# A change to a kernel

A Trainium2 kernel in Tile. Each change is traced through the code before it is run; then its result is given, and at the end why.

## The inputs

From the reference program:

~~~python
D_MODEL = 1024
BATCH = 1
SEQ = 512
DEPTH = 1
DEC_BATCH = 8
DEC_SEQ = 1
PAST_LEN = 4096
PAGE_SIZE = 128
MIX_WIDTH = D_MODEL
N_HEADS = 8
QK_NOPE = 64
QK_ROPE = 32
V_DIM = 64
MLA_WIDTH = N_HEADS * V_DIM
Q_RANK = D_MODEL // 4
KV_RANK = D_MODEL // 8
CHUNK = 128
N_CG = 8
CG_WIDTH = MIX_WIDTH - MLA_WIDTH
CG_DIM = CG_WIDTH // N_CG
D_FF = 2816
CONV_W = 3
PLE_DIM = 256
ROPE_THETA = 10000.0
EPS = 1e-6
Q_BLOCK = 128
SCALE = (QK_NOPE + QK_ROPE) ** -0.5
OFF_KV = Q_RANK
OFF_KR = Q_RANK + KV_RANK
OFF_U = OFF_KR + QK_ROPE
OFF_V = OFF_U + CG_WIDTH
IN_WIDTH = OFF_V + CG_WIDTH
kernel_name = 'hybrid_mla_chunkmlp_convffn_ple_step'
~~~

The reference program's inputs, by name, type and shape:

~~~text
x_prompt: float32 [1, 512, 1024]
x_sample: float32 [8, 1, 1024]
cache_ckv: float32 [1, 320, 128, 128]
cache_krope: float32 [1, 320, 128, 32]
state_conv: float32 [1, 8, 2, 5632]
page_table: int32 [8, 32]
p_prompt: float32 [1, 1, 512, 256]
p_sample: float32 [1, 8, 1, 256]
attn_norm_w: float32 [1, 1024]
w_in: float32 [1, 1024, 1440]
q_norm_w: float32 [1, 256]
w_uq: float32 [1, 256, 768]
q_nope_norm_w: float32 [1, 64]
q_rope_norm_w: float32 [1, 32]
kv_norm_w: float32 [1, 128]
k_rope_norm_w: float32 [1, 32]
w_uk: float32 [1, 128, 8, 64]
k_nope_norm_w: float32 [1, 64]
w_uv: float32 [1, 128, 8, 64]
w_s: float32 [1, 8, 128, 128]
b_s: float32 [1, 8, 128]
w_o: float32 [1, 1024, 1024]
ffn_norm_w: float32 [1, 1024]
w_ff_in: float32 [1, 1024, 5632]
conv_w: float32 [1, 3, 5632]
conv_b: float32 [1, 5632]
w_ff_out: float32 [1, 2816, 1024]
ple_norm_w: float32 [1, 1024]
w_ple_gate: float32 [1, 1024, 1024]
w_ple_proj: float32 [1, 256, 1024]
ple_post_norm_w: float32 [1, 1024]
~~~

## The kernel

This version passes the check below. Parts that the changes do not touch are left out, as marked.

~~~python
from contextlib import ExitStack
import concourse.bass as bass
import concourse.tile as tile
from concourse import mybir, bass_isa
from concourse._compat import with_exitstack
F32 = mybir.dt.float32
F32R = mybir.dt.float32r
BF16 = mybir.dt.bfloat16
I32 = mybir.dt.int32
U32 = mybir.dt.uint32
AF = mybir.ActivationFunctionType
ALU = mybir.AluOpType
AX = mybir.AxisListType
PSUM = bass.MemoryType.PSUM
D = 1024
T = 512
B = 8
NT = T + B
HT = NT // 2
H = 8
DN = 64
DR = 32
DQ = DN + DR
R = 128
NPG = 32
NPOOL = 320
PAGE = 128
CGW = 512
# ... lines 29 to 37 stand in the diff
NAT = 8
@with_exitstack
def trunk_step(ctx: ExitStack, tc: tile.TileContext, I, O):
    nc = tc.nc
    cp = ctx.enter_context(tc.tile_pool(name="cp", bufs=1))
    up = ctx.enter_context(tc.tile_pool(name="up", bufs=1))
# ... lines 44 to 46 left out
    def nm(s):
        uid[0] += 1
        return f"{s}_{uid[0]}"
    def U(dt=F32):
        return up.tile([128, 1040], dt, tag="U", name=nm("u"), bufs=NU)
    def W(dt=F32):
        return up.tile([128, 1024], dt, tag="W", name=nm("w"), bufs=NW)
    def WR(dt=F32):
        return up.tile([128, 1024], dt, tag="WR", name=nm("wr"), bufs=NWR)
    def G(dt=F32):
# ... lines 57 to 62 stand in the diff
        return cp.tile(shape, dt, tag=name, name=name)
    def mm():
        return pmm.tile([128, 2, 512], F32, tag="mm", name=nm("mm"))
    def ms():
        return pms.tile([128, 512], F32, tag="ms", name=nm("ms"))
    def u3(t, a, b):
        return t[:, 0:a * b].rearrange("p (a b) -> p a b", a=a)
    def pair(n, dt=F32):
# ... lines 71 to 77 stand in the diff
        off[0] += n
        return cst[:, off[0] - n:off[0]]
    g_ff, g_pl, g_po, g_q = take(8), take(8), take(8), take(2)
    g_kv, g_kr, g_qr = take(128), take(32), take(32)
    pid = take(1)
    g_qn, g_kn = take(1), take(1)
    rope_t = take(320).rearrange("p (t f) -> p t f", t=5)
    ident = take(128)
    trilT = take(128)
# ... lines 87 to 97 stand in the diff
    for i, n in enumerate((256, 128, 32)):
        nc.vector.memset(c3[:, i:i + 1], n ** -0.5)
    def sub(dl, src, dh, eng="v"):
        (nc.vector if eng == "v" else nc.gpsimd).tensor_sub(dl, src, dh.bitcast(F32))
    def split(dh, dl, src, scale=None, h="a", l="v"):
        if h == "a":
            if scale is None:
                nc.scalar.copy(dh, src)
            else:
                nc.scalar.activation(dh, src, AF.Copy, scale=scale)
        else:
            nc.vector.tensor_copy(dh, src)
        if scale is None:
            sub(dl, src, dh, l)
        else:
            nc.vector.scalar_tensor_tensor(dl, src, scale, dh.bitcast(F32), op0=ALU.mult, op1=ALU.subtract)
    def mm3(out, lh, ll, rh, rl, start, stop):
        nc.tensor.matmul(out, lh, rh, start=start, stop=False)
        nc.tensor.matmul(out, lh, rl, start=False, stop=False)
        nc.tensor.matmul(out, ll, rh, start=False, stop=stop)
    def newton(out, var, y0, t):
        nc.vector.scalar_tensor_tensor(t, var, -0.5, t, op0=ALU.mult, op1=ALU.mult)
        nc.vector.scalar_tensor_tensor(out, t, 1.5, y0, op0=ALU.add, op1=ALU.mult)
    def rsqrt_big(out, var, y0, t):
        nc.scalar.activation(y0, var, AF.Ln)
        nc.scalar.activation(y0, y0, AF.Exp, scale=-0.5)
        nc.scalar.activation(t, y0, AF.Square)
        newton(out, var, y0, t)
    def rsqrt_small(out, var, y, t):
        nc.vector.tensor_scalar(y.bitcast(I32), var.bitcast(I32), 1, None, op0=ALU.arith_shift_right)
        nc.vector.tensor_scalar(y.bitcast(I32), y.bitcast(I32), -1.0, float(0x5F3759DF), op0=ALU.mult, op1=ALU.add)
        for i in range(3):
            nc.vector.tensor_mul(t, y, y)
            newton(out if i == 2 else y, var, y, t)
    wunits = []
    wtiles = []
    def wq_add(src, w, l="v", scale=None):
        wunits.append((src, w, l, scale))
        return len(wunits) - 1
    def wget(i, ahead=3):
        while len(wtiles) < min(i + 1 + ahead, len(wunits)):
            src, w, l, scale = wunits[len(wtiles)]
            raw = WR()
            nc.sync.dma_start(raw[:, 0:w], src)
            wh, wl = W(F32R), W(F32R)
            for a, b, sc in scale or [(0, w, None)]:
                split(wh[:, a:b], wl[:, a:b], raw[:, a:b], scale=sc, l=l)
            wtiles.append((wh, wl))
# ... lines 146 to 153 stand in the diff
        def add(self, src):
            q = G()
            nc.scalar.activation(q, src, AF.Square)
            if self.acc is None:
                self.acc = q
            else:
                nc.vector.tensor_add(self.acc, self.acc, q)
        def finish(self, out):
            var, y0, t = G(), G(), G()
            for b in range(2):
                bs = slice(b * HT, (b + 1) * HT)
                ps = ms()
                nc.tensor.matmul(ps[:, 0:HT], ones, self.acc[:, bs], start=True, stop=True)
                nc.vector.tensor_scalar(var[:, bs], ps[:, 0:HT], 1.0 / D, EPS, op0=ALU.mult, op1=ALU.add)
# ... lines 168 to 198 stand in the diff
    nc.vector.tensor_copy(rtok[:, 0:4], ps[:, 0:8].rearrange("p (t a) -> p t a", a=2)[:, :, 0])
    nc.vector.tensor_copy(rtok[:8, 4:5], ps[:8, 8:9])
    wget(k_uq[1], 1)
    ctok = WR()[:, 0:640].rearrange("p (t f) -> p t f", t=5)
    cnew = const([8, 128], F32, "cnew")
    krt = const([128, 5, 32], F32, "krt")
    gq96 = const([96, 1], F32, "gq96")
    nc.vector.tensor_mul(gq96, g_qn[:96], g_kn[:96])
    nc.vector.tensor_scalar(gq96, gq96, SCALE, None, op0=ALU.mult)
    nc.vector.tensor_mul(gqk8[:, 0], gqk8[:, 0], gqk8[:, 1])
    ct_h, ct_l = (up.tile([128, NT], F32R, tag="P2", name=nm("ct"), bufs=2) for _ in range(2))
    def rope_tables(dst, g):
# ... lines 211 to 257 stand in the diff
         kra[:, 160:320].rearrange(w5, t=5), kra[:, 320:480].rearrange(w5, t=5))
    for nme, src in (("ckv", ctok), ("krope", krt)):
        nc.sync.dma_start(O[nme][0:T].rearrange("(t p) f -> p t f", p=128), src[:, 0:4])
        nc.sync.dma_start(O[nme][T:NT], src[:8, 4])
    wuk32 = G()
    nc.sync.dma_start(wuk32[:, 0:512], I["w_uk"])
    wukq = []
    for s in range(2):
        th, tl = (up.tile([128, 2, 260], F32R, tag="P", name=nm("wuk"), bufs=4) for _ in range(2))
        split(th[:, :, 0:256], tl[:, :, 0:256], u3(wuk32, 2, 256))
        wukq.append((th, tl))
    wuq = [wget(k_uq[j], 0) for j in range(2)]
    def h96(t, n=128):
        return t[:n, 0:768].rearrange("p (h d) -> p h d", d=DQ)
# ... lines 272 to 283 stand in the diff
            pq = ms()
            for i in range(2):
                mm3(pq[:n, 0:384], qlat[t][:, i * 128:i * 128 + n], qlat[t][:, 256 + i * 128:256 + i * 128 + n],
# ... lines 287 to 293 stand in the diff
            nc.vector.tensor_reduce(stat[:n, t, 16 + hf * 4:20 + hf * 4], s3_[:, :, DN:DQ], axis=AX.X, op=ALU.add)
        pk = ms()
        for a in range(2):
# ... lines 297 to 320 stand in the diff
    for h in range(8):
        nc.tensor.transpose(ps[:96, h * 8:h * 8 + 8], qs_[:8, h * DQ:(h + 1) * DQ], ident[:8, :8])
    nc.vector.tensor_scalar(qgT.rearrange("p h b -> p (h b)"), ps[:96, 0:64], gq96[:, 0:1], None, op0=ALU.mult)
    nc.vector.tensor_mul(h96(ks_, 8)[:, :, 0:DN], h96(ks_, 8)[:, :, 0:DN], gqk8[:, 0:1].to_broadcast([8, 8, DN]))
    nc.vector.tensor_mul(qs_[:8, 0:768], qs_[:8, 0:768], ks_[:8, 0:768])
# ... lines 326 to 328 left out
    snall = const([128, 8, 8], F32, "snall")
# ... lines 330 to 334 left out
    ps = ms()
# ... lines 336 to 339 left out
    qbd = const([128, 8, 4, 8], F32, "qbd")
# ... lines 341 to 346 left out
    uT = [None] * 4
    for m in range(4):
        wh, wl = wget(k_u[m], 2)
        wh, wl = u3(wh, 8, 128), u3(wl, 8, 128)
        ps = mm()
# ... lines 352 to 356 left out
        uT[m] = A()
        nc.vector.tensor_mul(u3(uT[m], 2, HT), ps[:, :, 0:HT], u3(rstd_b, 2, HT))
        nc.scalar.activation(uT[m], uT[m], AF.Gelu_apprx_tanh)
    vps = [mm() for _ in range(3)]
    for j in range(4):
        wh, wl = wget(k_v[j], 2)
        for i in range(2):
            for t, (t0, n) in enumerate(TOK):
                sl = slice(t0, t0 + n)
                mm3(vps[t // 2][:n, t % 2], xh[j][:, i, sl], xl[j][:, i, sl], u3(wh, 2, 512)[:, i], u3(wl, 2, 512)[:, i],
                    j == 0 and i == 0, j == 3 and i == 1)
    wsr = WR()
    nc.sync.dma_start(wsr[:, 0:1024], I["wsT"])
# ... lines 370 to 383 stand in the diff
            nc.sync.dma_start(O["vp"], v[:, 0:512])
        if t == 4:
            nc.sync.dma_start(O["vs"], v[:8, 0:512])
            mx = G()
            m3 = mx[:8, 0:512].rearrange("p (g d) -> p g d", g=8)
            nc.vector.tensor_mul(m3, v[:8, 0:512].rearrange("p (g d) -> p g d", g=8), ws8[:, 0].unsqueeze(2).to_broadcast([8, 8, 64]))
            nc.vector.tensor_add(m3, m3, ws8[:, 1].unsqueeze(2).to_broadcast([8, 8, 64]))
# ... lines 391 to 402 stand in the diff
        for gp in range(4):
            o = ps[:, gp // 2, (gp % 2) * 256:(gp % 2) * 256 + 256]
            gs = slice(gp * 128, gp * 128 + 128)
            rs = slice(gp * 256, gp * 256 + 256)
            mm3(o, vh[:, gs], vl[:, gs], wsh[:, rs], wsl[:, rs], True, True)
        mt = G()
        mv = u3(mt, 4, 128)
        for i in range(2):
            pr = slice(64 * i, 64 * i + 64)
            for a in range(2):
                nc.vector.tensor_add(mv[pr, 2 * a:2 * a + 2],
# ... lines 414 to 422 stand in the diff
    for j in range(4):
        nc.sync.dma_start(
            ptq[32 * j:32 * j + 32], I["pt"].rearrange("a (g j) -> a j g", j=4)[:, j].to_broadcast([32, 64]))
    idx = const([128, 64], I32, "idx")
    nc.vector.tensor_scalar(idx, ptq, 32.0, pid, op0=ALU.mult, op1=ALU.add)
    page_dma = []
    pages = {}
    def s_load_group(b, g):
        if g == 0:
            sh, sl = wukq[b % 2]
            hf = "p (a h) -> p a h"
            nc.vector.tensor_copy(sh[:, :, 256:260], qtil[:, :, b].rearrange(hf, a=2))
            nc.vector.tensor_sub(sl[:, :, 256:260], qtil[:, :, b].rearrange(hf, a=2), sh[:, :, 256:260].bitcast(F32))
            pages[b] = (WR(), [])
        krT, pg = pages[b]
# ... lines 438 to 444 stand in the diff
            with ExitStack() as es:
                if pi >= 8:
# ... lines 447 to 485 stand in the diff
        nk = (qb + 1) * 128
        qs = slice(qb * 128, qb * 128 + 128)
        pS = mm()
        for c in range(2):
            (qh, ql), (kh, kl) = qk[2 * c], qk[2 * c + 1]
            s = pS[:, c, 0:nk]
            nc.tensor.matmul(s, qh[:96, qs], kh[:96, 0:nk], start=True, stop=False)
            nc.tensor.matmul(s, qh[:96, qs], kl[:96, 0:nk], start=False, stop=False)
            nc.tensor.matmul(s, ql[:96, qs], kh[:96, 0:nk], start=False, stop=False)
            nc.tensor.matmul(s[:, nk - 128:nk], identb, maskb, start=False, stop=True)
        mx, sm = S(), S()
        nc.vector.tensor_reduce(mx[:, 0:2], pS[:, :, 0:nk], axis=AX.X, op=ALU.max, negate=True)
        p3 = u3(WR(), 2, 512)
# ... lines 499 to 519 stand in the diff
        elif qb % 2:
            nb = (qb + 1) // 2
            split(u3(th, 2, 512)[:, 0:nb], u3(tl, 2, 512)[:, 0:nb], pT[:, 0:nb])
# ... lines 523 to 581 stand in the diff
        nc.vector.tensor_mul(raw, raw, ss)
        nc.vector.tensor_add(sc[:, 0:256], sc[:, 0:256], raw)
        m1, m2 = S(), S()
        nc.vector.tensor_reduce(m1[:, 0:8], sc.rearrange("p (c h) -> p h c", h=8), axis=AX.X, op=ALU.max)
        nc.gpsimd.partition_all_reduce(m2[:, 0:8], m1[:, 0:8], 128, bass_isa.ReduceOp.max)
        s3 = sc.rearrange("p (c h) -> p c h", h=8)
        nc.vector.tensor_sub(s3, s3, m2[:, 0:8].unsqueeze(1).to_broadcast([128, 33, 8]))
# ... lines 589 to 636 stand in the diff
    for gp in range(4):
        nc.tensor.matmul(ps[:, gp * 16:gp * 16 + 16], wuv32[:, gp * 128:(gp + 1) * 128],
                         olT[:, 2 * gp:2 * gp + 2].rearrange("p h b -> p (h b)"), start=True, stop=True)
    for i in range(2):
# ... lines 641 to 647 stand in the diff
        for f in range(f0, f0 + nf):
            for m in (f, NFF + f):
                k_fi[m] = wq_add(I["w_ffi"][m], 1024)
        for m in range(8):
            k_fo[th, m] = wq_add(I["w_ffo"][th][m], nf * 128)
    k_pp = [wq_add(I["w_pp"][a], 1024) for a in range(2)]
    k_pg = [wq_add(I["w_pg"][m], 1024) for m in range(8)]
    def proj(k, acts, nk, order=None):
        wh, wl = wget(k)
        wh, wl = u3(wh, nk, 128), u3(wl, nk, 128)
        ps = mm()
# ... lines 659 to 675 left out
        ps = proj(k_o[m], cat, 8, [4, 5, 6, 7, 0, 1, 2, 3])
# ... lines 677 to 698 left out
        t = up.tile([128, NT + 2], F32, tag="P", name=nm("abuf"), bufs=4)
# ... lines 700 to 704 left out
        ps = proj(k_fi[m], lambda kt: (hnh[kt // 2][:, kt % 2], hnl[kt // 2][:, kt % 2]), 8)
# ... lines 706 to 717 left out
    for th, (f0, nf) in enumerate(THIRDS):
# ... lines 719 to 725 left out
        for m in range(8):
            ps = proj(k_fo[th, m], lambda kt: (acth[kt // 2][:, kt % 2], actl[kt // 2][:, kt % 2]), nf)
            xv = x[m // 2][:, m % 2]
            nc.vector.tensor_add(halves(xv), halves(xv), ps[:, :, 0:HT])
            if th == 2:
                if m % 2 == 0:
                    hph += pair(1, F32R)
                    hpl += pair(1, F32R)
# ... lines 734 to 743 stand in the diff
    for a in range(2):
        wh, wl = wget(k_pp[a])
        wh = wh[:, 0:1024].rearrange("p (m k c) -> p m k c", m=4, k=2)
        wl = wl[:, 0:1024].rearrange("p (m k c) -> p m k c", m=4, k=2)
        for mi in range(4):
# ... lines 749 to 759 left out
    for m in range(8):
        ps = proj(k_pg[m], lambda kt: (hph[kt // 2][:, kt % 2], hpl[kt // 2][:, kt % 2]), 8)
        ev = e[m // 2][:, m % 2]
        nc.vector.scalar_tensor_tensor(ev, ev, g_po[:, m:m + 1], rse, op0=ALU.mult, op1=ALU.mult)
        sg = A()
# ... lines 765 to 769 left out
def _layout(inp):
# ... lines 771 to 774 left out
    def tiles(w):
# ... lines 776 to 796 left out
    row8 = np.zeros((128, 272), f)
    row8[:8] = np.concatenate([over(g["q_nope_norm_w"][0], 8), over(g["k_nope_norm_w"][0], 8), over(g["w_s"][0, :, 0, 0], 8),
                               over(g["b_s"][0, :, 0], 8), e8, np.where(e8 > 0, 0.0, NEG).astype(f)], 1)
    cw = np.stack([vec(g["conv_w"][0, 0]), vec(g["conv_w"][0, 1]), vec(g["conv_w"][0, 2]), vec(g["conv_b"][0])], 2)
    a["cst"] = np.concatenate(
        [vec(g["ffn_norm_w"][0]), vec(g["ple_norm_w"][0]), vec(g["ple_post_norm_w"][0]),
# ... lines 803 to 809 stand in the diff
    a["w_qkr"] = ac(w[:, 0:416].reshape(4, 2, 128, 416).transpose(0, 2, 1, 3).reshape(4, 128, 832))
    a["w_u"] = tiles(w[:, 416:928]).reshape(4, 128, 1024)
    a["w_v"] = ac(w[:, 928:1440].reshape(4, 2, 128, 512).transpose(0, 2, 1, 3).reshape(4, 128, 1024))
    a["w_uq"] = ac(g["w_uq"][0].reshape(2, 128, 2, 384).transpose(2, 1, 0, 3).reshape(2, 128, 768))
    a["w_uk"] = ac(g["w_uk"][0].reshape(128, 512))
# ... lines 815 to 833 left out
def kernel(**inputs):
# ... lines 835 to 839 left out
    I = {k: nc.dram_tensor(k, v.shape, mybir.dt.from_np(v.dtype), kind="ExternalInput").ap() for k, v in arrays.items()}
# ... lines 841 to 857 left out
~~~

## The check

Each version is built for the chip and then run in the instruction-level simulator with its race detector on. The run must end, and the outputs must be finite and agree with the reference within bounds. A version can fail by a data race, a semaphore race, a deadlock, NaN or inf, wrong values, a read of memory that it has not written, or a refusal by the build. The simulator fills memory that was never written with NaN and refuses most reads of bytes that still belong to an earlier tile. Tile gives a tile its slot at its first write; tiles of one tag take their slots in the order in which the code first writes them, while other ready work may be reordered; a deadlock over slots is found when the kernel is built.

## Change 1, to the kernel above

~~~diff
--- before.py
+++ after.py
@@ -29,9 +29,9 @@
 NFF = 22
 SCALE = float(DQ) ** -0.5
 EPS = 1e-6
-NCONST = 1373
+NCONST = 1381
 NEG = -1.0e30
-NU = 22
+NU = 20
 NW = 9
 NWR = 3
 NG = 10
@@ -57,6 +57,8 @@
         return up.tile([128, 520], dt, tag="G", name=nm("g"), bufs=NG)
     def A(dt=F32):
         return up.tile([128, 520], dt, tag="A", name=nm("a"), bufs=NAT)
+    def Q():
+        return up.tile([128, 512], F32, tag="sq", name=nm("sq"), bufs=3)
     def S(w=16, dt=F32):
         return up.tile([128, w], dt, tag=f"s{w}", name=nm("s"), bufs=10 if w == 16 else 1)
     def const(shape, dt, name):
@@ -71,7 +73,6 @@
         return [u3(U(dt), 2, NT) for _ in range(n)]
     g_at = const([128, 8], F32, "g_at")
     nc.sync.dma_start(g_at, I["g_at"])
-    x = pair(4)
     cst = const([128, NCONST], F32, "cst")
     off = [0]
     def take(n):
@@ -87,11 +88,10 @@
     maskf = take(128)
     cw = take(176).rearrange("p (m k) -> p m k", k=4)
     row8 = take(272)
+    sel = take(8)
     gqk8 = row8[:8, 0:128].rearrange("p (a d) -> p a d", a=2)
     ws8 = row8[:8, 128:144].rearrange("p (a d) -> p a d", a=2)
     eye8 = row8[:8, 144:272].rearrange("p (a d) -> p a d", a=2)
-    eps = const([128, 1], F32, "eps")
-    nc.vector.memset(eps, EPS)
     ones = const([128, 128], F32, "ones")
     nc.vector.memset(ones, 1.0)
     c3 = const([128, 3], F32, "c3")
@@ -146,8 +146,8 @@
         return wtiles[i]
     k_qkr = [wq_add(I["w_qkr"][j], 832) for j in range(4)]
     k_uq = [wq_add(I["w_uq"][j], 768, scale=[(i * 384, i * 384 + 384, g_q[:, i:i + 1]) for i in range(2)]) for j in range(2)]
-    k_u = [wq_add(I["w_u"][m], 1024) for m in range(4)]
-    k_v = [wq_add(I["w_v"][j], 1024) for j in range(4)]
+    k_u = [wq_add(I["w_u"][m], 1024, l="g") for m in range(4)]
+    k_v = [wq_add(I["w_v"][j], 1024, l="g") for j in range(4)]
     class Norm:
         def __init__(self):
             self.acc = None
@@ -168,31 +168,42 @@
             rsqrt_big(out, var, y0, t)
     nc.scalar.preload_act_table_set("natural_log_exp_and_others")
     TOK = [(0, 128), (128, 128), (256, 128), (384, 128), (512, 8)]
+    ORD = (4, 0, 1, 2, 3)
     xh, xl = [], []
     zps = [mm() for _ in range(3)]
+    n0 = Norm()
+    wz = []
+    rstd_b = const([128, NT], F32, "rstd_b")
+    rtok = const([128, 5], F32, "rtok")
+    nc.gpsimd.memset(rtok, 1.0)
+    def z_mm(t, j):
+        t0, n = TOK[t]
+        sl = slice(t0, t0 + n)
+        wh, wl = wz[j]
+        for i in range(2):
+            mm3(zps[t // 2][:n, t % 2, 0:416], xh[j][:, i, sl], xl[j][:, i, sl], u3(wh, 2, 416)[:, i], u3(wl, 2, 416)[:, i],
+                j == 0 and i == 0, j == 3 and i == 1)
     for j in range(4):
-        nc.sync.dma_start(x[j], I["xT"][j])
-        h_, l_ = u3(U(F32R), 2, NT), u3(U(F32R), 2, NT)
+        xr = u3(U(), 2, NT)
+        h_, v = pair(2, F32R)
+        if j:
+            nc.sync.dma_start(xr, I["xT"][j])
+        for i in range(2):
+            if j == 0:
+                nc.sync.dma_start(xr[:, i], I["xT"][j][:, i])
+            g = g_at[:, 2 * j + i:2 * j + i + 1]
+            nc.scalar.activation(h_[:, i], xr[:, i], AF.Copy, scale=g)
+            n0.add(xr[:, i])
+            nc.vector.scalar_tensor_tensor(v[:, i], xr[:, i], g, h_[:, i].bitcast(F32), op0=ALU.mult, op1=ALU.subtract)
         xh.append(h_)
-        xl.append(l_)
-        for i in range(2):
-            split(h_[:, i], l_[:, i], x[j][:, i], scale=g_at[:, 2 * j + i:2 * j + i + 1])
-        wh, wl = wget(k_qkr[j], 0)
+        xl.append(v)
+        wz.append(wget(k_qkr[j], 0))
         if j == 1:
             nc.sync.dma_start(cst, I["cst"])
-        for i in range(2):
-            for t, (t0, n) in enumerate(TOK):
-                sl = slice(t0, t0 + n)
-                mm3(zps[t // 2][:n, t % 2, 0:416], h_[:, i, sl], l_[:, i, sl], u3(wh, 2, 416)[:, i], u3(wl, 2, 416)[:, i],
-                    j == 0 and i == 0, j == 3 and i == 1)
-    n0 = Norm()
-    for j in range(4):
-        for i in range(2):
-            n0.add(x[j][:, i])
-    rstd_b = const([128, NT], F32, "rstd_b")
+        if j < 2:
+            for t in ORD:
+                z_mm(t, j)
     n0.finish(rstd_b)
-    rtok = const([128, 5], F32, "rtok")
-    nc.gpsimd.memset(rtok, 1.0)
     ps = ms()
     for t, (t0, n) in enumerate(TOK):
         nc.tensor.matmul(ps[:n, 2 * t:2 * t + 2], rstd_b[0:1, t0:t0 + n], ones[0:1, 0:2], start=True, stop=True)
@@ -211,47 +222,57 @@
         nc.vector.tensor_mul(dst[:, :, 0:32], rope_t[:, :, 0:32], g.unsqueeze(1).to_broadcast([128, 5, 32]))
         nc.vector.tensor_mul(dst[:, :, 32:48], rope_t[:, :, 32:48], g[:, 16:32].unsqueeze(1).to_broadcast([128, 5, 16]))
         nc.vector.tensor_mul(dst[:, :, 48:64], rope_t[:, :, 48:64], g[:, 0:16].unsqueeze(1).to_broadcast([128, 5, 16]))
-    def rope(dst, src, cos, sn, a, b):
-        nc.vector.tensor_mul(a, src, cos)
-        nc.vector.tensor_mul(b[:, :, 0:16], src[:, :, 16:32], sn[:, :, 0:16])
-        nc.vector.tensor_mul(b[:, :, 16:32], src[:, :, 0:16], sn[:, :, 16:32])
-        nc.vector.tensor_add(dst, a, b)
+    def rope(dst, src, cos, sn, a, b, eng=nc.vector):
+        eng.tensor_mul(a, src, cos)
+        eng.tensor_mul(b[:, :, 0:16], src[:, :, 16:32], sn[:, :, 0:16])
+        eng.tensor_mul(b[:, :, 16:32], src[:, :, 0:16], sn[:, :, 16:32])
+        eng.tensor_add(dst, a, b)
     rt = G()
     rt_k = rt[:, 0:320].rearrange("p (t f) -> p t f", t=5)
     rope_tables(rt_k, g_kr)
-    zr = [G() for _ in range(5)]
-    nc.gpsimd.memset(zr[4][:, 0:416], 1.0)
-    for t, (t0, n) in enumerate(TOK):
-        nc.scalar.copy(zr[t][:n, 0:416], zps[t // 2][:n, t % 2, 0:416])
-    rs3, ssq, y0, tt, comb = S(), S(), S(), S(), S()
-    junk = G()
+    zr, qlat = {}, {}
+    rs3 = S()
+    kra = G()
     def t3(s):
         return s[:, 0:15].rearrange("p (t i) -> p t i", t=5)
     nc.vector.tensor_mul(t3(rs3), rtok.unsqueeze(2).to_broadcast([128, 5, 3]), c3.unsqueeze(1).to_broadcast([128, 5, 3]))
-    for t in range(5):
-        for i, (a, b) in enumerate(((0, 256), (256, 384), (384, 416))):
-            k = t * 3 + i
-            nc.scalar.activation(junk[:, a:b], zr[t][:, a:b], AF.Square, scale=rs3[:, k:k + 1], accum_out=ssq[:, k:k + 1])
-    nc.vector.tensor_scalar(ssq[:, 0:15], ssq[:, 0:15], EPS, None, op0=ALU.add)
-    rsqrt_small(comb[:, 0:15], ssq[:, 0:15], y0[:, 0:15], tt[:, 0:15])
-    nc.vector.tensor_mul(t3(comb), t3(comb), rtok.unsqueeze(2).to_broadcast([128, 5, 3]))
-    kra = G()
-    qlat = []
-    for t, (t0, n) in enumerate(TOK):
-        k = t * 3
-        z = zr[t]
-        nc.vector.tensor_scalar(z[:, 0:256], z[:, 0:256], comb[:, k:k + 1], None, op0=ALU.mult)
-        nc.vector.scalar_tensor_tensor(ctok[:, t], z[:, 256:384], comb[:, k + 1:k + 2], g_kv, op0=ALU.mult, op1=ALU.mult)
-        nc.vector.tensor_scalar(kra[:, t * 32:t * 32 + 32], z[:, 384:416], comb[:, k + 2:k + 3], None, op0=ALU.mult)
-        pt_ = ms()
-        for i in range(2):
-            nc.tensor.transpose(pt_[:, i * 128:i * 128 + n], z[:n, i * 128:(i + 1) * 128], ident[:n, :n])
-        nc.tensor.transpose(pt_[:, 256:256 + n], ctok[:n, t], ident[:n, :n])
-        q = G(F32R)
-        qv = q[:, 0:512].rearrange("p (a i n) -> p a i n", a=2, i=2)[:, :, :, 0:n]
-        split(qv[:, 0], qv[:, 1], pt_[:, 0:256].rearrange("p (i n) -> p i n", i=2)[:, :, 0:n])
-        split(ct_h[:, t0:t0 + n], ct_l[:, t0:t0 + n], pt_[:, 256:256 + n])
-        qlat.append(q)
+    for ts_ in ((4, 0, 1), (2, 3)):
+        ssq, y0, tt, comb = S(), S(), S(), S()
+        lo, hi = (0, 15) if 4 in ts_ else (6, 12)
+        nc.gpsimd.memset(ssq, 1.0)
+        for t in ts_:
+            n = TOK[t][1]
+            for j in (2, 3):
+                z_mm(t, j)
+            zr[t] = G()
+            if t == 4:
+                nc.gpsimd.memset(zr[4][:, 0:416], 1.0)
+            z = zps[t // 2][:n, t % 2, 0:416]
+            nc.scalar.copy(zr[t][:n, 0:416], z)
+            junk = Q()
+            for i, (a, b) in enumerate(((0, 256), (256, 384), (384, 416))):
+                k = t * 3 + i
+                nc.scalar.activation(junk[:n, a:b], z[:, a:b], AF.Square, scale=rs3[:n, k:k + 1], accum_out=ssq[:n, k:k + 1])
+        nc.vector.tensor_scalar(ssq[:, lo:hi], ssq[:, lo:hi], EPS, None, op0=ALU.add)
+        rsqrt_small(comb[:, lo:hi], ssq[:, lo:hi], y0[:, lo:hi], tt[:, lo:hi])
+        nc.vector.tensor_mul(t3(comb)[:, lo // 3:hi // 3], t3(comb)[:, lo // 3:hi // 3],
+                             rtok[:, lo // 3:hi // 3].unsqueeze(2).to_broadcast([128, (hi - lo) // 3, 3]))
+        for t in ts_:
+            t0, n = TOK[t]
+            k = t * 3
+            z = zr[t]
+            nc.vector.tensor_scalar(z[:, 0:256], z[:, 0:256], comb[:, k:k + 1], None, op0=ALU.mult)
+            nc.vector.scalar_tensor_tensor(ctok[:, t], z[:, 256:384], comb[:, k + 1:k + 2], g_kv, op0=ALU.mult, op1=ALU.mult)
+            nc.vector.tensor_scalar(kra[:, t * 32:t * 32 + 32], z[:, 384:416], comb[:, k + 2:k + 3], None, op0=ALU.mult)
+            pt_ = ms()
+            for i in range(2):
+                nc.tensor.transpose(pt_[:, i * 128:i * 128 + n], z[:n, i * 128:(i + 1) * 128], ident[:n, :n])
+            nc.tensor.transpose(pt_[:, 256:256 + n], ctok[:n, t], ident[:n, :n])
+            q = G(F32R)
+            qv = q[:, 0:512].rearrange("p (a i n) -> p a i n", a=2, i=2)[:, :, :, 0:n]
+            split(qv[:, 0], qv[:, 1], pt_[:, 0:256].rearrange("p (i n) -> p i n", i=2)[:, :, 0:n])
+            split(ct_h[:, t0:t0 + n], ct_l[:, t0:t0 + n], pt_[:, 256:256 + n])
+            qlat[t] = q
     nc.gpsimd.tensor_copy(cnew, ctok[:8, 4])
     w5 = "p (t f) -> p t f"
     rope(krt, kra[:, 0:160].rearrange(w5, t=5), rt_k[:, :, 0:32], rt_k[:, :, 32:64],
@@ -272,12 +293,12 @@
     rt = G()
     rt_q = rt[:, 0:320].rearrange("p (t f) -> p t f", t=5)
     rope_tables(rt_q, g_qr)
-    qtok, ktok = [], []
+    qtok, ktok = {}, {}
     stat, rsd = const([128, 5, 24], F32, "stat"), const([128, 5, 24], F32, "rsd")
     nc.gpsimd.memset(stat, 1.0)
-    for t, (t0, n) in enumerate(TOK):
-        qtok.append(U())
-        ktok.append(U())
+    for t in ORD:
+        t0, n = TOK[t]
+        qtok[t], ktok[t] = U(), U()
         q3, k3 = h96(qtok[t], n), h96(ktok[t], n)
         for hf in range(2):
             wh, wl = wuq[hf]
@@ -287,7 +308,7 @@
                     u3(wh, 2, 384)[:, i], u3(wl, 2, 384)[:, i], i == 0, i == 1)
             hs = slice(hf * 4, hf * 4 + 4)
             nc.scalar.copy(q3[:, hs], pq[:n, 0:384].rearrange("p (h d) -> p h d", d=DQ))
-            sq = G()
+            sq = Q()
             nc.scalar.activation(sq[:n, 0:384], pq[:n, 0:384], AF.Square)
             s3_ = sq[:n, 0:384].rearrange("p (h d) -> p h d", d=DQ)
             nc.vector.tensor_reduce(stat[:n, t, hf * 4:hf * 4 + 4], s3_[:, :, 0:DN], axis=AX.X, op=ALU.add)
@@ -297,24 +318,25 @@
             mm3(pk[:n, a * 256:a * 256 + 256], ct_h[:, t0:t0 + n], ct_l[:, t0:t0 + n],
                 wukq[0][0][:, a, 0:256], wukq[0][1][:, a, 0:256], True, True)
         nc.scalar.copy(k3[:, :, 0:DN], pk[:n].rearrange("p (h d) -> p h d", d=DN))
-        sk = G()
+        sk = Q()
         nc.scalar.activation(sk[:n, 0:512], pk[:n], AF.Square)
         nc.vector.tensor_reduce(stat[:n, t, 8:16], sk[:n, 0:512].rearrange("p (h d) -> p h d", d=DN), axis=AX.X, op=ALU.add)
     nc.vector.tensor_scalar(stat[:, :, 0:16], stat[:, :, 0:16], 1.0 / DN, EPS, op0=ALU.mult, op1=ALU.add)
     nc.vector.tensor_scalar(stat[:, :, 16:24], stat[:, :, 16:24], 1.0 / DR, EPS, op0=ALU.mult, op1=ALU.add)
     yt = G()
     rsqrt_small(rsd.rearrange("p t k -> p (t k)"), stat.rearrange("p t k -> p (t k)"), yt[:, 0:120], yt[:, 120:240])
-    for t in (4, 0, 1, 2, 3):
+    for t in ORD:
         n = TOK[t][1]
+        eng = nc.gpsimd if t > 1 and t < 4 else nc.vector
         q3, k3 = h96(qtok[t], n), h96(ktok[t], n)
-        nc.vector.tensor_mul(k3[:, :, 0:DN], k3[:, :, 0:DN], rsd[:n, t, 8:16].unsqueeze(2).to_broadcast([n, 8, DN]))
-        nc.vector.tensor_copy(k3[:, :, DN:DQ], krt[:n, t:t + 1].to_broadcast([n, 8, DR]))
-        nc.vector.tensor_mul(q3[:, :, 0:DN], q3[:, :, 0:DN], rsd[:n, t, 0:8].unsqueeze(2).to_broadcast([n, 8, DN]))
-        nc.vector.tensor_mul(q3[:, :, DN:DQ], q3[:, :, DN:DQ], rsd[:n, t, 16:24].unsqueeze(2).to_broadcast([n, 8, DR]))
+        eng.tensor_mul(k3[:, :, 0:DN], k3[:, :, 0:DN], rsd[:n, t, 8:16].unsqueeze(2).to_broadcast([n, 8, DN]))
+        nc.scalar.copy(k3[:, :, DN:DQ], krt[:n, t:t + 1].to_broadcast([n, 8, DR]))
+        eng.tensor_mul(q3[:, :, 0:DN], q3[:, :, 0:DN], rsd[:n, t, 0:8].unsqueeze(2).to_broadcast([n, 8, DN]))
+        eng.tensor_mul(q3[:, :, DN:DQ], q3[:, :, DN:DQ], rsd[:n, t, 16:24].unsqueeze(2).to_broadcast([n, 8, DR]))
         ab = G()
         rope(q3[:, :, DN:DQ], q3[:, :, DN:DQ], rt_q[:n, t, 0:32].unsqueeze(1).to_broadcast([n, 8, DR]),
              rt_q[:n, t, 32:64].unsqueeze(1).to_broadcast([n, 8, DR]),
-             ab[:n, 0:256].rearrange("p (h d) -> p h d", d=DR), ab[:n, 256:512].rearrange("p (h d) -> p h d", d=DR))
+             ab[:n, 0:256].rearrange("p (h d) -> p h d", d=DR), ab[:n, 256:512].rearrange("p (h d) -> p h d", d=DR), eng)
     qs_, ks_ = qtok[4], ktok[4]
     qgT = const([96, 8, 8], F32, "qgT")
     ps = ms()
@@ -370,14 +392,14 @@
     nc.vector.tensor_mul(u3(wsr, 8, 128), u3(wsr, 8, 128), trilT.unsqueeze(1).to_broadcast([128, 8, 128]))
     wsh, wsl = W(F32R), W(F32R)
     split(wsh[:, 0:1024], wsl[:, 0:1024], wsr[:, 0:1024])
-    sgh, sgl = pair(2, F32R), pair(2, F32R)
-    vg = []
-    for t, (t0, n) in enumerate(TOK):
-        if t % 2 == 0:
-            vw = u3(W(), 2, 512)
-        vg.append(vw[:, t % 2])
-        nc.scalar.activation(vg[t][:n], vps[t // 2][:n, t % 2], AF.Gelu_apprx_tanh, scale=rtok[:n, t:t + 1])
-    for t in (4, 0, 1, 2, 3):
+    sgr = pair(2)
+    vg = {}
+    for t in ORD:
+        n = TOK[t][1]
+        vg[t] = G()
+        nc.scalar.activation(vg[t][:n, 0:512], vps[t // 2][:n, t % 2], AF.Gelu_apprx_tanh, scale=rtok[:n, t:t + 1])
+    tc.keep_in_program_order(nc.scalar.preload_act_table_set("natural_log_exp_and_others"))
+    def mix(t):
         t0, n = TOK[t]
         v = vg[t]
         if t == 3:
@@ -391,12 +413,9 @@
             ps = ms()
             for gp in range(4):
                 nc.tensor.transpose(ps[:, gp * 8:gp * 8 + 8], mx[:8, gp * 128:(gp + 1) * 128], ident[:8, :8])
-            sgt = S(32)
             for gp in range(4):
-                nc.vector.tensor_mul(sgt[:, gp * 8:gp * 8 + 8], ps[:, gp * 8:gp * 8 + 8], uT[gp][:, T:NT])
-            for a in range(2):
-                split(sgh[a][:, :, T:NT], sgl[a][:, :, T:NT], sgt[:, a * 16:a * 16 + 16].rearrange("p (g b) -> p g b", g=2))
-            continue
+                nc.vector.tensor_mul(sgr[gp // 2][:, gp % 2, T:NT], ps[:, gp * 8:gp * 8 + 8], uT[gp][:, T:NT])
+            return
         vh, vl = A(F32R), A(F32R)
         split(vh[:, 0:512], vl[:, 0:512], v[:, 0:512])
         ps = mm()
@@ -414,9 +433,7 @@
                                      ps[pr, a].rearrange("p (g c t) -> p g c t", c=2, t=128)[:, :, i],
                                      u3(bsb, 4, 128)[pr, 2 * a:2 * a + 2])
         for gp in range(4):
-            nc.vector.tensor_mul(mv[:, gp], mv[:, gp], uT[gp][:, t0:t0 + n])
-        for a in range(2):
-            split(sgh[a][:, :, t0:t0 + n], sgl[a][:, :, t0:t0 + n], mv[:, 2 * a:2 * a + 2])
+            nc.gpsimd.tensor_mul(sgr[gp // 2][:, gp % 2, t0:t0 + n], mv[:, gp], uT[gp][:, t0:t0 + n])
     pts = const([1, 256], I32, "pts")
     nc.sync.dma_start(pts, I["pt"])
     ptq = const([128, 64], I32, "ptq")
@@ -438,7 +455,7 @@
         nc.gpsimd.indirect_dma_start(
             krT[:, g * 128:(g + 1) * 128], None, I["krT"],
             bass.IndirectOffsetOnAxis(ap=idx.bitcast(U32)[:, b * 8 + g:b * 8 + g + 1], axis=0))
-        pv = u3(U() if b % 2 else W(), 4, 256)
+        pv = u3(page_tile(b, g), 4, 256)
         pg.append(pv)
         for j in range(4):
             pi = b * NPG + g * 4 + j
@@ -447,39 +464,45 @@
                     es.enter_context(tc.issue_after(page_dma[pi - 8].ins))
                 r = nc.sync.value_load(pts[0:1, pi:pi + 1])
             page_dma.append(nc.sync.dma_start(pv[:, j], I["pages"][bass.ds(r, 1)].rearrange("a p f -> (a p) f")))
+    def page_tile(b, g):
+        if b == 0 or (b > 1 and g in (1, 4, 7)):
+            return W()
+        return U()
     def s_load(b):
         for g in range(8):
             s_load_group(b, g)
-    for g in range(4):
-        s_load_group(0, g)
     identb = const([128, 128], BF16, "identb")
     nc.vector.tensor_copy(identb, ident)
     maskb = const([128, 128], BF16, "maskb")
     nc.vector.tensor_copy(maskb, maskf)
     wuv32 = G()
     nc.sync.dma_start(wuv32[:, 0:512], I["w_uv"])
-    wuvh, wuvl = G(F32R), G(F32R)
-    split(wuvh[:, 0:512], wuvl[:, 0:512], wuv32[:, 0:512])
-    ath, atl = pair(2, F32R), pair(2, F32R)
+    wuv = u3(W(F32R), 2, 512)
+    split(wuv[:, 0], wuv[:, 1], wuv32[:, 0:512])
+    atr = pair(2)
     pq_ = {}
-    def pa_prep(hp):
-        cs = slice(hp * 128, hp * 128 + 128)
-        ps = ms()
-        for t in range(4):
-            ts_ = slice(t * 128, t * 128 + 128)
-            mm3(ps[:, ts_], ct_h[:, ts_], ct_l[:, ts_], wuvh[:, cs], wuvl[:, cs], True, True)
-        vh, vl = G(F32R), G(F32R)
-        split(vh[:, 0:512], vl[:, 0:512], ps)
-        qk = []
-        for h in (2 * hp, 2 * hp + 1):
-            for src, sc in ((qtok, gq96), (ktok, None)):
-                ps = ms()
-                for t in range(4):
-                    nc.tensor.transpose(ps[:96, t * 128:(t + 1) * 128], src[t][:, h * DQ:(h + 1) * DQ], ident)
-                th, tl = (A(F32R), A(F32R)) if h % 2 else (G(F32R), G(F32R))
-                split(th[:96, 0:512], tl[:96, 0:512], ps[:96], scale=None if sc is None else sc[:, 0:1])
-                qk.append((th, tl))
-        pq_[hp] = (vh, vl, qk)
+    def prep_items(hp):
+        qk = [None] * 4
+        pq_[hp] = [None, None, qk]
+        def v_step():
+            cs = slice(hp * 128, hp * 128 + 128)
+            ps = ms()
+            for t in range(4):
+                ts_ = slice(t * 128, t * 128 + 128)
+                mm3(ps[:, ts_], ct_h[:, ts_], ct_l[:, ts_], wuv[:, 0, cs], wuv[:, 1, cs], True, True)
+            vh, vl = G(F32R), G(F32R)
+            split(vh[:, 0:512], vl[:, 0:512], ps)
+            pq_[hp][0:2] = vh, vl
+        def t_step(c, w):
+            h = 2 * hp + c
+            src, sc = ((qtok, gq96), (ktok, None))[w]
+            ps = ms()
+            for t in range(4):
+                nc.tensor.transpose(ps[:96, t * 128:(t + 1) * 128], src[t][:, h * DQ:(h + 1) * DQ], ident)
+            th, tl = (A(F32R), A(F32R)) if c else (G(F32R), G(F32R))
+            split(th[:96, 0:512], tl[:96, 0:512], ps[:96], scale=None if sc is None else sc[:, 0:1])
+            qk[2 * c + w] = (th, tl)
+        return [lambda: t_step(0, 0), lambda: t_step(0, 1), lambda: t_step(1, 0), lambda: t_step(1, 1), v_step]
     pst = {}
     def pa_score(hp, qb):
         qk = pq_[hp][2]
@@ -499,21 +522,19 @@
         for c in range(2):
             nc.scalar.activation(p3[:, c, 0:nk], pS[:, c, 0:nk], AF.Exp, bias=mx[:, c:c + 1], accum_out=sm[:, c:c + 1])
         nc.vector.reciprocal(sm[:, 0:2], sm[:, 0:2])
-        dg = up.tile([128, 256], F32, tag="ss", name=nm("dg"), bufs=2)
+        dg = up.tile([128, 256], F32, tag="dg", name=nm("dg"), bufs=2)
         for c in range(2):
             nc.vector.tensor_scalar(dg[:, c * 128:c * 128 + 128], ident, sm[:, c:c + 1], None, op0=ALU.mult)
         pst[hp, qb] = (p3, dg)
-    def pa_out(hp, qb):
-        p3, dg = pst.pop((hp, qb))
-        vh, vl, _ = pq_[hp]
-        qs = slice(qb * 128, qb * 128 + 128)
+    def pa_t(hp, qb):
+        p3, dg = pst[hp, qb]
         pT = mm()
         for k in range(qb + 1):
             for c in range(2):
                 o = (k % 2) * 256 + c * 128
                 nc.tensor.matmul(pT[:, k // 2, o:o + 128], p3[:, c, k * 128:(k + 1) * 128], dg[:, c * 128:c * 128 + 128],
                                  start=True, stop=True)
-        th, tl = W(F32R), W(F32R)
+        th, tl = U(F32R), U(F32R)
         w = (qb + 1) * 256
         if qb == 0:
             split(th[:, 0:w], tl[:, 0:w], pT[:, 0, 0:w])
@@ -523,59 +544,74 @@
         else:
             split(th[:, 0:512], tl[:, 0:512], pT[:, 0])
             split(th[:, 512:768], tl[:, 512:768], pT[:, 1, 0:256])
+        pst[hp, qb] = (th, tl)
+    def pa_out(hp, qb):
+        th, tl = pst.pop((hp, qb))
+        vh, vl, _ = pq_[hp]
+        qs = slice(qb * 128, qb * 128 + 128)
         po = ms()
         for k in range(qb + 1):
             ks = slice(k * 128, k * 128 + 128)
             mm3(po[:, 0:256], vh[:, ks], vl[:, ks], th[:, k * 256:k * 256 + 256], tl[:, k * 256:k * 256 + 256], k == 0, k == qb)
         for c in range(2):
             pr = slice(64 * c, 64 * c + 64)
-            split(ath[hp // 2][pr, hp % 2, qs], atl[hp // 2][pr, hp % 2, qs], po[pr, c * 128:c * 128 + 128])
-    blocks = [(hp, qb) for hp in range(4) for qb in range(4)]
-    pa_prep(0)
-    pa_score(0, 0)
-    for i, (hp, qb) in enumerate(blocks):
-        if i + 1 < 16:
-            if qb == 3:
-                pa_prep(hp + 1)
-            pa_score(*blocks[i + 1])
-        pa_out(hp, qb)
-    for g in range(4, 8):
-        s_load_group(0, g)
+            nc.scalar.copy(atr[hp // 2][pr, hp % 2, qs], po[pr, c * 128:c * 128 + 128])
     olT = const([128, 8, 8], F32, "olT")
     csp = {}
     bst = {}
-    def s_split(b, g):
+    def s_split(n):
+        if n >= 64:
+            return
+        b, g = n // 8, n % 8
         pv = pages[b][1][g]
-        ch, cl = A(F32R), A(F32R)
-        nc.scalar.copy(u3(ch, 4, 128), pv[:, :, 0:128])
-        sub(u3(cl, 4, 128), pv[:, :, 0:128], u3(ch, 4, 128), "g")
-        csp[b, g] = (ch, cl)
-    def s_group(b, g):
-        if g == 0:
-            ss = up.tile([128, 256], F32, tag="ss", name=nm("ss"), bufs=2)
-            raw = up.tile([128, 256], F32, tag="raw", name=nm("raw"), bufs=2)
-            sc = up.tile([128, 264], F32, tag="sc", name=nm("sc"), bufs=2)
-            nc.vector.tensor_copy(sc[:, 256:264], snall[:, b])
-            bst[b] = (ss, raw, sc)
+        if n < 12:
+            t = U(F32R)
+            ch, cl = t[:, 0:512], t[:, 512:1024]
+        else:
+            ch, cl = A(F32R)[:, 0:512], A(F32R)[:, 0:512]
+        raw = pv[:, :, 0:128]
+        nc.scalar.copy(u3(ch, 4, 128), raw)
+        sub(u3(cl, 4, 128), raw, u3(ch, 4, 128), "g")
+        csp[n] = (ch, cl)
+    def s_page(q):
+        n, j = q // 4, q % 4
+        b, g = n // 8, n % 8
+        if j == 0:
+            for m in (n + 2, n + 3):
+                if m not in csp and (m == n + 2 or m > 12):
+                    s_split(m)
+            if g == 0:
+                ss = up.tile([128, 256], F32, tag="ss", name=nm("ss"), bufs=2)
+                raw = up.tile([128, 256], F32, tag="raw", name=nm("raw"), bufs=2)
+                sc = up.tile([128, 288], F32, tag="sc", name=nm("sc"), bufs=2)
+                nc.gpsimd.memset(sc[:, 264:288], 0.0)
+                nc.vector.tensor_copy(sc[:, 256:264], snall[:, b])
+                bst[b] = (ss, raw, sc)
         ss, raw, sc = bst[b]
         sh, sl = wukq[b % 2]
-        ch, cl = csp.pop((b, g))
-        krT = pages[b][0]
-        pr = ms()
-        nc.tensor.matmul(pr[:, 0:32], krT[:, g * 128:(g + 1) * 128], qbd[:, b].rearrange("p j h -> p (j h)"), start=True, stop=True)
-        nc.scalar.copy(sc[:, g * 32:(g + 1) * 32], pr[:, 0:32])
-        for j in range(4):
-            c = g * 4 + j
-            ps = mm()
-            js = slice(j * 128, j * 128 + 128)
-            for a in range(2):
-                mm3(ps[:, a, 0:260], ch[:, js], cl[:, js], sh[:, a], sl[:, a], True, True)
-            sq = G()
-            nc.scalar.activation(u3(sq, 2, 256), ps[:, :, 0:256], AF.Square)
-            nc.vector.tensor_copy(raw[:, c * 8:c * 8 + 8].rearrange("p (a h) -> p a h", a=2), ps[:, :, 256:260])
-            nc.vector.tensor_reduce(ss[:, c * 8:c * 8 + 8], sq[:, 0:512].rearrange("p (h d) -> p h d", d=DN), axis=AX.X, op=ALU.add)
+        ch, cl = csp[n]
+        krT, pg = pages[b]
+        if j == 0:
+            pr = ms()
+            nc.tensor.matmul(pr[:, 0:32], krT[:, g * 128:(g + 1) * 128], qbd[:, b].rearrange("p j h -> p (j h)"),
+                             start=True, stop=True)
+            nc.scalar.copy(sc[:, g * 32:(g + 1) * 32], pr[:, 0:32])
+        c = g * 4 + j
+        ps = mm()
+        js = slice(j * 128, j * 128 + 128)
+        for a in range(2):
+            mm3(ps[:, a, 0:260], ch[:, js], cl[:, js], sh[:, a], sl[:, a], True, True)
+        sq = Q()
+        nc.scalar.activation(u3(sq, 2, 256), ps[:, :, 0:256], AF.Square)
+        nc.scalar.copy(raw[:, c * 8:c * 8 + 8].rearrange("p (a h) -> p a h", a=2), ps[:, :, 256:260])
+        nc.vector.tensor_reduce(ss[:, c * 8:c * 8 + 8], sq.rearrange("p (h d) -> p h d", d=DN), axis=AX.X, op=ALU.add)
+        if j == 3:
+            csp.pop(n)
+            if g == 7:
+                s_softmax(b)
     def s_softmax(b):
-        ss, raw, sc = bst[b]
+        ss, raw, scp = bst[b]
+        sc = scp[:, 0:264]
         yt = G()
         nc.vector.tensor_scalar(ss, ss, 1.0 / DN, EPS, op0=ALU.mult, op1=ALU.add)
         rsqrt_big(ss, ss, yt[:, 0:256], yt[:, 256:512])
@@ -589,48 +625,89 @@
         nc.scalar.activation(sc, sc, AF.Exp)
         psum = S()
         nc.vector.tensor_reduce(psum[:, 0:8], sc.rearrange("p (c h) -> p h c", h=8), axis=AX.X, op=ALU.add)
-        bst[b] = (s3, psum)
-    pvs = {}
-    def s_pv(b, g):
-        s3, psum = bst[b]
-        pg = pages[b][1]
-        if g == 0:
-            pvs[b] = ms()
-        po = pvs[b]
-        for j in range(4):
-            c = g * 4 + j
-            nc.tensor.matmul(po[:8, 0:128], s3[:, c], pg[g][:, j, 128:256], start=(c == 0), stop=False)
-        if g < 7:
-            return
-        nc.tensor.matmul(po[:8, 0:128], s3[:8, 32], cnew, start=False, stop=True)
-        nc.tensor.matmul(po[:8, 128:130], psum[:, 0:8], ones[:, 0:2], start=True, stop=True)
+        bst[b] = (scp, psum)
+    def s_pv(b):
+        scp, psum = bst.pop(b)
+        pg = pages.pop(b)[1]
+        po = ms()
+        for c in range(32):
+            q = 32 * (c % 4)
+            nc.tensor.matmul(po[q:q + 32, 0:128], scp[:, c * 8:c * 8 + 32], pg[c // 4][:, c % 4, 128:256],
+                             start=(c < 4), stop=(c >= 29), tile_position=(0, q))
+        nc.tensor.matmul(po[0:32, 0:128], scp[:8, 256:288], cnew, start=False, stop=True, tile_position=(0, 0))
+        bst[b] = (po, psum)
+    def s_fin(b):
+        po, psum = bst.pop(b)
+        ol = Q()[:, 0:128]
+        nc.scalar.copy(ol, po[:, 0:128])
+        pt_ = ms()
+        nc.tensor.matmul(pt_[:, 0:8], ol, sel, start=True, stop=True)
+        nc.tensor.matmul(pt_[:, 8:16], ones, psum[:, 0:8], start=True, stop=True)
         rc = S()
-        nc.vector.reciprocal(rc[:8, 0:1], po[:8, 128:129])
-        ol = up.tile([128, 128], F32, tag="ol", name=nm("ol"), bufs=1)
-        nc.vector.tensor_scalar(ol[:8, 0:128], po[:8, 0:128], rc[:8, 0:1], None, op0=ALU.mult)
-        pt_ = ms()
-        nc.tensor.transpose(pt_[:, 0:8], ol[:8, 0:128], ident[:8, :8])
-        nc.vector.tensor_copy(olT[:, :, b], pt_[:, 0:8])
+        nc.vector.reciprocal(rc[:, 0:8], pt_[:, 8:16])
+        nc.vector.tensor_mul(olT[:, :, b], pt_[:, 0:8], rc[:, 0:8])
+    cur = [0]
+    def split_all(tiles, l):
+        hs, ls = [], []
+        for v in tiles:
+            hs += pair(1, F32R)
+            ls += pair(1, F32R)
+            split(hs[-1], ls[-1], v, l=l)
+        return hs, ls
+    def s_pages(k):
+        for _ in range(k):
+            s_page(cur[0])
+            cur[0] += 1
+    s_load(0)
+    s_split(0)
+    s_split(1)
+    p0 = prep_items(0)
+    mix(4)
+    p0[0]()
+    mix(0)
+    p0[1]()
+    mix(1)
+    mix(2)
+    p0[4]()
+    mix(3)
+    p0[2]()
+    p0[3]()
+    blocks = [(hp, qb) for hp in range(4) for qb in range(4)]
+    pa_score(0, 0)
+    for i, (hp, qb) in enumerate(blocks):
+        if qb == 0 and hp < 3:
+            pitems = prep_items(hp + 1)
+        if i + 1 < 16:
+            if qb == 3:
+                pitems[4]()
+            pa_score(*blocks[i + 1])
+        s_pages(1)
+        pa_t(hp, qb)
+        for it in pitems[qb:(qb + 1 if qb < 2 else 4)] if hp < 3 and qb < 3 else ():
+            it()
+        s_pages(1)
+        pa_out(hp, qb)
+        if i >= 10 and i < 14:
+            s_load_group(1, i - 10)
     k_o = [wq_add(I["w_o"][m], 1024) for m in range(8)]
-    PV_AT = {2: (0, 1), 3: (2,), 4: (3, 4), 5: (5,), 6: (6,), 7: (7,)}
-    s_load(1)
-    s_split(0, 0)
-    for n in range(64):
+    while cur[0] < 256:
+        n = cur[0] // 4
         b, g = n // 8, n % 8
-        if n + 1 < 64:
-            s_split((n + 1) // 8, (n + 1) % 8)
-        s_group(b, g)
-        if b > 0:
-            for q in PV_AT.get(g, ()):
-                s_pv(b - 1, q)
-                if b + 1 < B:
-                    s_load_group(b + 1, q)
-        if b == 7 and g == 7:
+        s_pages(4)
+        if n + 4 < 16:
+            s_load_group((n + 4) // 8, (n + 4) % 8)
+        if g == 5:
+            s_pv(b - 1)
+        if g == 6:
+            s_fin(b - 1)
+        if 16 <= n + 6 < 64:
+            s_load_group((n + 6) // 8, (n + 6) % 8)
+        if n == 60:
+            sgh, sgl = split_all(sgr, "g")
+        if n == 63:
             wget(k_o[0], 2)
-        if g == 7:
-            s_softmax(b)
-    for q in range(8):
-        s_pv(7, q)
+    s_pv(7)
+    s_fin(7)
     wuv32 = G()
     nc.sync.dma_start(wuv32[:, 0:512], I["w_uv"])
     ps = ms()
@@ -641,7 +718,11 @@
         pr = slice(64 * i, 64 * i + 64)
         for a in range(2):
             src = ps[pr, a * 32:a * 32 + 32].rearrange("p (g h b) -> p g h b", h=2, b=8)[:, :, i]
-            split(ath[a][pr, :, T:NT], atl[a][pr, :, T:NT], src)
+            nc.vector.tensor_copy(atr[a][pr, :, T:NT], src)
+    ath, atl = split_all(atr, "v")
+    x = pair(4)
+    for j in range(4):
+        nc.sync.dma_start(x[j], I["xT"][j])
     THIRDS = [(0, 8), (8, 8), (16, 6)]
     k_fi, k_fo = {}, {}
     for th, (f0, nf) in enumerate(THIRDS):
@@ -734,10 +815,11 @@
                 split(hph[m // 2][:, m % 2], hpl[m // 2][:, m % 2], xv, scale=g_pl[:, m:m + 1])
                 np_.add(xv)
     nc.sync.dma_start(O["conv"], convb)
-    per = U()
-    peh, pel = u3(U(F32R), 2, NT), u3(U(F32R), 2, NT)
-    nc.sync.dma_start(u3(per, 2, NT), I["peT"])
-    split(peh, pel, u3(per, 2, NT))
+    peh, pel = pair(2, F32R)
+    for i in range(2):
+        pe = A()
+        nc.sync.dma_start(pe, I["peT"][:, i])
+        split(peh[:, i], pel[:, i], pe)
     np_.finish(rstd_b)
     e = pair(4)
     ne = Norm()
@@ -803,7 +885,8 @@
          vec(g["q_norm_w"][0]), over(g["kv_norm_w"][0]), over(g["k_rope_norm_w"][0]), over(g["q_rope_norm_w"][0]),
          (np.arange(128) % 32).astype(f)[:, None], col(g["q_nope_norm_w"][0]), col(g["k_nope_norm_w"][0]),
          tab.reshape(128, 320), np.eye(128, dtype=f), np.triu(np.ones((128, 128), f)),
-         np.where(np.tril(np.ones((128, 128))) > 0, 0.0, NEG).astype(f), cw.reshape(128, 176), row8], 1)
+         np.where(np.tril(np.ones((128, 128))) > 0, 0.0, NEG).astype(f), cw.reshape(128, 176), row8,
+         np.tile(np.eye(32, 8, dtype=f), (4, 1))], 1)
     a["pt"] = g["page_table"].reshape(1, 256)
     a["hist"] = ac(g["state_conv"][0].transpose(2, 1, 0).reshape(44, 128, 2, 8).transpose(1, 0, 2, 3).reshape(128, 704))
     w = g["w_in"][0]
~~~

### Trace

**Step 1. The hunks in order.**
- Constants: `NCONST` 1373 to 1381, `NU` 22 to 20; new tag `sq` (3 x 512 fp32); `x = pair(4)` moved late; `eps` removed; `sel = take(8)`.
- `k_u`, `k_v` low halves move to GpSimd.
- Front: `xr` staging, norm sums inside the load loop, `z_mm` split over j, `zr`/`qlat`/`ssq` in two token groups.
- Q/K: `ORD`, dicts, `Q()` scratch, GpSimd rope for t = 2, 3.
- Mixer: `vg` in tag G, `mix(t)`, fp32 `sgr`.
- Pages: `page_tile` picks W or U; attention becomes `prep_items`, `pa_t`, `pa_out`, with `s_pages` interleaved.
- Decode: `s_split(n)`, `s_page(q)`, column-tiled `s_pv`, `s_fin`; `split_all`; `peT` through A; host adds the `sel` columns.

**Step 2. Constants and space.** The host appends `np.tile(np.eye(32, 8), (4, 1))`, 128 x 8, after `row8`; 1373 + 8 = 1381, and `take(8)` follows `take(272)`. Bytes per partition: U -8320, `sq` +6144, `dg` +2048, `sc` +192, `ol` -512, small ones near -128. The total falls. Whether `eps` has a reader in the omitted lines cannot be settled from the print.

**Step 3. Front loop.** At j = 0 both halves of `xr` are loaded before use; at j = 1..3 one DMA covers both. U order is xr, h, v: twelve tiles, under 20. `wz` holds 8 W of 9. `wget(k_uq[1], 1)` then asks for six more W; `wz[0]` and `wz[1]` are last read in the j < 2 loop, so five slots are open, and the sixth opens after the `z_mm` calls of j = 2. Could those wait on W? They touch only `zps`, `xh`, `xl`, `wz`, so no cycle. `ctok` is the fourth WR after three raws and takes the first raw's slot.

**Step 4. Statistics in two groups.** First trip, t = 4, 0, 1: columns 12..14 and 0..5 of `ssq` are accumulated, columns 6..11 keep the memset 1.0; `lo, hi = 0, 15`. Second trip, t = 2, 3: columns 6..11, `lo, hi = 6, 12`. Rows 8..127 of t = 4 are 1.0 in `ssq`, `zr[4]` and `rtok`. Each token block has its own bank of `zps`, and every j = 3 matmul precedes its reads in the code. G in this stretch: `rt`, `kra`, three `zr`, three `qlat` make 8, and two more `zr` make 10; the first three `zr` free after their transposes. Covered.

**Step 5. GpSimd operands.** `eng` works on `q3`, `k3`, `rsd`, `rt_q`, `ab`, all SBUF; `sgr` is multiplied from `mv` and `uT`, also SBUF. The PSUM reader in `mix(4)` stays on `nc.vector`. The Trainium skill's PSUM page bars GpSimd from PSUM, and nothing added breaks that.

**Step 6. W at the first pages.** W first writes run `wsh`, `wsl`, `wuv`, then eight pages: 11 for 9 slots. Pages 6 and 7 must await `wsh` and `wsl`, last read in `mix(3)`, which stands after `s_load(0)` in the code. A cycle? `mix` needs A, G, mm, ms and U slots. A: four `uT` plus two pairs make 8. G: `bsb`, five `vg`, `wuv32`, `mx`, then th/tl make 10, shrinking afterwards. U: `s_split(0)` and `s_split(1)` need only pages 0 and 1, and `xh`/`xl` are free by then. Nothing in `mix` reads page 6 or 7, so other ready work proceeds. Then 8 pages + `wuv` fill exactly 9.

**Step 7. Attention slots.** G at qb = 1: four qk, two V, four next qk make 10. At qb = 3 `pitems[4]()` adds two, but `pa_score(hp, 3)` was written one trip earlier, so four are freed: 2 + 4 + 2 = 8. A at qb = 2: 4 + 4 = 8. WR: at i = 11 `krT` of b = 0 and b = 1 and p3(11) hold all three, while `pa_score(12)` stands before `pa_t(11)`. p3(12) waits on `pa_t(11)`, which reads p3(11) and `dg(11)`, needs an mm slot and two U. pS(12), the page's `ps` and pT(11) are three mm tiles, and the page's tile drains by itself. No edge leads back to p3(12).

**Step 8. U in attention.** Eight `qtok`/`ktok`, `sgr` 2, `atr` 2, three splits, two th/tl: 17. Pages of b = 1 start at the end of i = 10, after `pitems[2:4]` of hp = 2 has read `qtok` and `ktok` for the last time; then 4 + 3 + 2 + 4 = 13.

**Step 9. Page schedule.** Attention consumes pages 0..31, so the loop starts at n = 8.
- n = 6 splits group 8, loaded at i = 10; n = 7 splits 9 from i = 11; n = 10 splits 12 and 13, loaded at n = 8 and 9; n = 13 splits 16, loaded at n = 10.
- At n = 10 group 14 and then group 16 load, ahead of 15. For pi = 64 `page_dma[56]` exists (60 entries); for pi = 60, `page_dma[52]`. Every referenced DMA was issued earlier.
- U peaks before `s_pv(1)` at n = 21: 8 + 5 + 2 + 4 = 19. W at n = 11: 8 + 1 = 9, and `s_pv(0)` at n = 13 frees eight.
- A from n = 12: groups n..n+3, 8 tiles.
- n = 60: 5 + 5 + 2 + 2 + 4 = 18 U. n = 63: 3 + 6 = 9 W.
- `wukq[b % 2]` is rewritten at n = 8b - 6; batch b - 2 ended at 8b - 9.

**Step 10. `s_pv`.** For c = 31, columns 248..279 of `scp` are read; exp writes 0..263 and the memset 264..287. The last matmul reads 256..287 on 8 rows. Each c writes 32 rows at `q`, started at c < 4. Does one start erase another group's bits? The Trainium skill's PSUM page gives the zero region as bank x written quadrants, so four quadrants are independent. Stops fall at c = 29, 30, 31 and at `cnew` for quadrant 0. Rows 8..31 of each quadrant hold products with neighbouring weights: finite, dropped by the zeros of `sel`. K = 8 against K = 128 at the same column: both use array rows 0..31, and the TensorE page keeps matmuls in program order. Column tiles may share a bank on disjoint partitions.

**Step 11. `s_fin`.** `ol` transposed by `sel` gives [128 ranks, 8 heads], summing four quadrants; `ones` times `psum` gives each head's total on all partitions. `po` and the next group's `pr` use `ms`; `po` is released by the `ol` copy, before `pt_` is written. `sc` with 2 bufs: batch b leaves at 8b + 13, before batch b + 2 starts at 8b + 16.

**Step 12. Tail.** `atr` columns 0..511 come from `pa_out`, 512..519 from the last loop, before `split_all`. `sgr` is complete before n = 60. `x` is reloaded after; its four U fit beside `sgh`, `sgl`, `ath`, `atl`. The first two `THIRDS` passes need 4 + 8 + 8 = 20 U. `peh`/`pel` have both halves written. Omitted lines there cannot be traced.

**Step 13. Weighing.** No fault followed from the printed lines. The tightest waits are W for pages 6 and 7 and WR at i = 11; both resolve through work independent of the waiting tile. The riskiest new access is the 32-column window of `scp`, closed by `nc.gpsimd.memset(sc[:, 264:288], 0.0)`, with `sel` discarding the extra rows. The expectation is a pass, with remaining doubt on slot order and on fp32 column tiling in the builder.

Verdict before the run: it passes the check (chance of passing: 80 in 100).

### Result

The version passed the check.

## Why change 1 passed

A near version deadlocked:

~~~text
DeadlockException: Deadlock detected!
Tile abuf_1287_7660 (needed by I-7661, InstMemset from kernel.py::765) is waiting for a slot of tag 'P' of pool 'up' (bufs=4); all of that tag's slots are held by wuk_82_481, wuk_83_482, wuk_84_485, wuk_85_486.
Tile sc_616_3497 (needed by I-3498, InstTensorCopy from kernel.py::586) is waiting for a slot of tag 'sc' of pool 'up' (bufs=2); all of that tag's slots are held by sc_237_1543, sc_514_2879.
Tile a_218_1458 (needed by I-1459, InstTensorCopy from kernel.py::108) is waiting for a slot of tag 'A' of pool 'up' (bufs=8); all of that tag's slots are held by a_145_843, a_150_901, a_155_959, a_160_1017, a_210_1419, a_211_1420, a_216_1453, a_217_1454.
[cut]
~~~

From that version to this one (the hunks that bear on the fault; 19 others are left out):

~~~diff
--- before.py
+++ after.py
@@ -424,5 +417,5 @@
                 nc.vector.tensor_mul(sgr[gp // 2][:, gp % 2, T:NT], ps[:, gp * 8:gp * 8 + 8], uT[gp][:, T:NT])
             return
-        vh, vl = A(F32R), vg[t]
+        vh, vl = A(F32R), A(F32R)
         split(vh[:, 0:512], vl[:, 0:512], v[:, 0:512])
         ps = mm()
@@ -658,8 +664,13 @@
     p0 = prep_items(0)
     mix(4)
-    for t in range(4):
-        p0[t]()
-        mix(t)
+    p0[0]()
+    mix(0)
+    p0[1]()
+    mix(1)
+    mix(2)
     p0[4]()
+    mix(3)
+    p0[2]()
+    p0[3]()
     blocks = [(hp, qb) for hp in range(4) for qb in range(4)]
     pa_score(0, 0)
~~~

The tightest place is tag `A`, eight slots, while the mixer and the first attention preparation overlap. Four are `uT`, last read in `mix(3)`. Each mix except `mix(4)`, which returns earlier, takes `vh, vl = A(F32R), A(F32R)`, which its own matmuls release. `mix(3)` stands before `p0[2]()` and `p0[3]()`, so 4 + 2 + 2 is the most the mixes need, and the four long-lived `qk` tiles queue behind work that can finish.

The near version ran `p0[t]()` then `mix(t)` for t = 0..3. Its `p0[2]` and `p0[3]` took four `A` tiles before the `vh` of `mix(3)`. The message fits: `a_218` waits, and the held tiles end in `a_210`, `a_211`, `a_216`, `a_217`, the numbers the name counter gives to those two steps; `a_145` to `a_160` are likely `uT`. That is 4 + 4 held and a ninth wanted, even with one `A` per mix. `uT` frees only through `mix(3)`. The `qk` tiles free through the scores, whose `pS` likely queues behind the `mm` tile of `mix(3)`; the cut message does not show that edge. The waits of `sc_616` and `abuf` likely follow downstream.

The deciding rule, first writes of one tag in code order, is the check's. The earlier kernel finished every mix before `pa_prep(0)`.

On a chip. No chip run of this version is shown, and a pass in the simulator leaves that open.

The trace in hindsight. Step 6 came nearest to deciding it: "four `uT` plus two pairs make 8" is right, but it did not ask where the four `A` tiles of `p0[2]` and `p0[3]` fall relative to `mix(3)`, and the closing step ranked W and WR as the tightest waits instead. Recounts agree elsewhere: 6 W from the second `wget`, 10 G, 19 U at n = 21, 9 W at n = 11, 18 U at n = 60, columns 248 to 279. Step 12's 4 + 8 + 8 rests partly on left-out lines. The pass settles, for the builder and simulator only, the doubts over `eps`, slot order and column tiling.

To carry over. When two pieces of work that share a tag are interleaved, list the tag's first writes in code order with each tile's last reader, and check that long-lived tiles do not fill the slots ahead of a tile whose own step must run to release the others.
